# A change to a kernel

A Trainium2 kernel in Tile for eight cores. Each change is traced through the code before it is run; then its result is given, and at the end why.

## The inputs

From the reference program:

~~~python
D_MODEL = 1024
BATCH = 1
SEQ = 512
DEPTH = 2
HEAD_DIM = 64
N_GROUPS = D_MODEL // HEAD_DIM
N_MEM_HEADS = 4
N_MIX_HEADS = N_GROUPS - N_MEM_HEADS
D_MIX = N_MIX_HEADS * HEAD_DIM
D_MEM = N_MEM_HEADS * HEAD_DIM
CHUNK = 128
Q_BLOCK = 128
N_MEM_TOKENS = 256
D_FF = 4 * D_MODEL
N_A_LAYERS = DEPTH - DEPTH // 2
N_B_LAYERS = DEPTH // 2
DN_ALPHA = (2 * DEPTH) ** 0.25
DN_BETA = (8 * DEPTH) ** -0.25
LN_EPS = 1e-5
kernel_name = "yoco_gmlp_fox_memory_hybrid"
_drawn_inputs = setup_float32
def setup_float32(seed: int = 0) -> dict:
    key = jax.random.key(0)
    ks = jax.random.split(key, 20)
    f32 = jnp.float32
    d = D_MODEL
    nrm = lambda k, shp: jax.random.normal(k, shp, f32)
    x = nrm(ks[0], (BATCH, SEQ, d))
    mem = nrm(ks[1], (BATCH, N_MEM_TOKENS, d))
    a_w_in = nrm(ks[2], (N_A_LAYERS, d, 2 * D_MIX + D_MEM)) * d ** -0.5
    a_sgu_ln_g = 1.0 + 0.02 * nrm(ks[3], (N_A_LAYERS, D_MIX))
    a_sgu_ln_b = 0.02 * nrm(ks[4], (N_A_LAYERS, D_MIX))
    a_w_s = nrm(ks[5], (N_A_LAYERS, N_MIX_HEADS, CHUNK, CHUNK)) * (0.5 * CHUNK ** -0.5)
    a_b_s = 1.0 + 0.02 * nrm(ks[6], (N_A_LAYERS, N_MIX_HEADS, CHUNK))
    kv_wk = nrm(ks[7], (d, D_MIX)) * d ** -0.5
    kv_wv = nrm(ks[8], (d, D_MIX)) * d ** -0.5 * DN_BETA
    kv_wf = nrm(ks[9], (d, N_MIX_HEADS)) * d ** -0.5
    kv_w = jnp.concatenate([kv_wk, kv_wv, kv_wf], axis=-1)
    kv_b_f = jnp.linspace(1.0, 6.0, N_MIX_HEADS, dtype=f32) + 0.01 * nrm(ks[10], (N_MIX_HEADS,))
    b_w_q = nrm(ks[11], (N_B_LAYERS, d, D_MIX + D_MEM)) * d ** -0.5
    mk = nrm(ks[12], (DEPTH, d, D_MEM)) * d ** -0.5
    mv = nrm(ks[13], (DEPTH, d, D_MEM)) * d ** -0.5 * DN_BETA
    mem_w_kv = jnp.concatenate([mk, mv], axis=-1)
    w_o = nrm(ks[14], (DEPTH, D_MIX + D_MEM, d)) * (D_MIX + D_MEM) ** -0.5 * DN_BETA
    ln_g = 1.0 + 0.02 * nrm(ks[15], (DEPTH, 2, d))
    ln_b = 0.02 * nrm(ks[16], (DEPTH, 2, d))
    w_up = nrm(ks[17], (DEPTH, d, D_FF)) * d ** -0.5
    w_down = nrm(ks[18], (DEPTH, D_FF, d)) * D_FF ** -0.5 * DN_BETA
    return {"x": x, "mem": mem, "a_w_in": a_w_in, "a_sgu_ln_g": a_sgu_ln_g,
            "a_sgu_ln_b": a_sgu_ln_b, "a_w_s": a_w_s, "a_b_s": a_b_s,
            "kv_w": kv_w, "kv_b_f": kv_b_f, "b_w_q": b_w_q, "mem_w_kv": mem_w_kv,
            "w_o": w_o, "ln_g": ln_g, "ln_b": ln_b, "w_up": w_up, "w_down": w_down}
def setup_float32(seed=0):
    import zlib
    import numpy as np
    out = dict(_drawn_inputs(seed))
    spreads = {}
    factors = {'mem': 4.469, 'a_sgu_ln_g': 28.711, 'a_sgu_ln_b': 29.714, 'a_b_s': 8.0, 'mem_w_kv': 3.627}
    for name, (base, spread) in spreads.items():
        noise = np.random.default_rng([zlib.crc32(name.encode()), seed]).standard_normal(out[name].shape)
        drawn = base * np.exp(spread * noise) if base else spread * noise
        out[name] = __import__('jax').numpy.asarray(drawn.astype(out[name].dtype))
    for name, factor in factors.items():
        out[name] = (out[name] * factor).astype(out[name].dtype)
    return out
def setup_inputs():
    return {k: jnp.asarray(v).astype(jnp.bfloat16) for k, v in setup_float32(0).items()}
~~~

## The kernel

This version passes the check below.

~~~python
import concourse.bass as bass
from concourse import mybir
BF = mybir.dt.bfloat16
F32 = mybir.dt.float32
F32R = mybir.dt.float32r
AF = mybir.ActivationFunctionType
ALU = mybir.AluOpType
AX = mybir.AxisListType
GROUPS = [list(range(8))]
ALPHA = 4.0 ** 0.25
EPS = 1e-5
NEG = -1e30
def input_shard_spec():
    return {
        "w_up": (None, None, ("core_a", "core_b", "hbm")),
        "w_down": (None, ("core_a", "core_b", "hbm"), None),
    }
def kernel(tc, ins, outs):
    nc = tc.nc
    out = outs[0]
    with (
        tc.sbuf_pool(name="wts", bufs=1) as wp,
        tc.sbuf_pool(name="work", bufs=2) as sp,
        tc.psum_pool(name="psum", bufs=1) as pp,
        tc.manual_schedule(engines={mybir.EngineType.PE, mybir.EngineType.Activation, mybir.EngineType.DVE, mybir.EngineType.SP}),
    ):
        _body(tc, nc, ins, out, wp, sp, pp)
def _body(tc, nc, ins, out, wp, sp, pp):
    def mm_tile():
        return pp.tile([128, 512], F32, name="mm", tag="mm", bufs=4)
    def acc_tile():
        return pp.tile([128, 512], F32, name="acc", tag="acc", bufs=1)
    def sm_tile():
        return pp.tile([128, 512], F32, name="sm", tag="sm", bufs=1)
    def tr_tile():
        return pp.tile([128, 1024], BF, name="tr", tag="tr", bufs=2)
    def trf_tile():
        return pp.tile([128, 512], F32, name="trf", tag="tr", bufs=2)
    def exchange(kind, dst, src, stream):
        with tc.collective(replica_groups=GROUPS, shared_outs=[dst], sems=1, stream=stream) as cc:
            (recv,) = cc.sems
            if kind == "ag":
                inc = cc.remote_dma_broadcast_einops(dst, src, remote_sem=recv, repeat="R p f -> S p R f")
            else:
                inc = cc.remote_dma_broadcast_einops(dst, src, remote_sem=recv, rearrange="R p S f -> S p R f")
            cc.wait_inc(recv, inc, acquire=[dst])
    def after(later, earlier, sync):
        cls = mybir.DependencyClass.Sync if sync else mybir.DependencyClass.NoSync
        tc.add_manual_dep(later.ins, earlier.ins.name, mybir.DependencyInfo(cls, mybir.DependencyReason.DATA), reason="order")
    issued = []
    gate = []
    def load(dst, src):
        i = nc.sync.dma_start(out=dst, in_=src)
        if len(issued) >= 3:
            after(i, issued[-3], True)
        for g in gate:
            after(i, g, True)
        gate.clear()
        issued.append(i)
    apid = nc.scalar.partition_id()
    apair = apid // 2
    ahp = apid + apair
    vpid = nc.vector.partition_id()
    x_sb = wp.tile([128, 4, 1024], BF, name="x_sb", tag="xg11")
    for c in range(4):
        nc.sync.dma_start(out=x_sb[:, c], in_=ins["x"][0, c * 128:(c + 1) * 128, :])
    mem_sb = wp.tile([128, 2, 1024], BF, name="mem_sb", tag="rs_s0")
    nc.sync.dma_start(out=mem_sb[:], in_=ins["mem"][0].rearrange("(c p) d -> p c d", p=128))
    pid = nc.sync.partition_id()
    pair = pid // 2
    hp = pid + pair
    w_in = wp.tile([128, 8, 320], BF, name="w_in")
    a_w_in = ins["a_w_in"][0].rearrange("(k p) f -> p k f", p=128)
    nc.scalar.dma_start(out=w_in[:, :, 128:256], in_=a_w_in[:, :, bass.ds(ahp * 64 + 768, 128)])
    w_mem = []
    for l in range(2):
        wm = wp.tile([128, 8, 128], BF, name=f"w_mem{l}")
        w_mem.append(wm)
    def load_mem_w(l, go):
        mw = ins["mem_w_kv"][l].rearrange("(k p) f -> p k f", p=128)
        go(w_mem[l][:, :, 0:64], mw[:, :, bass.ds(pair * 64, 64)])
        go(w_mem[l][:, :, 64:128], mw[:, :, bass.ds(pair * 64 + 256, 64)])
    load_mem_w(0, lambda dst, src: issued.append(nc.sync.dma_start(out=dst, in_=src)))
    issued.append(nc.scalar.dma_start(out=w_in[:, :, 256:320], in_=a_w_in[:, :, bass.ds(apair * 64 + 1536, 64)]))
    issued.append(nc.scalar.dma_start(out=w_in[:, :, 0:128], in_=a_w_in[:, :, bass.ds(ahp * 64, 128)]))
    ws = wp.tile([128, 2, 128], BF, name="ws")
    nc.sync.dma_start(out=ws[:], in_=ins["a_w_s"][0, bass.ds(hp, 2)].rearrange("h t s -> t h s"))
    bet = wp.tile([128, 128], BF, name="bet")
    nc.sync.dma_start(out=bet[:], in_=ins["a_sgu_ln_b"][:, bass.ds(hp * 64, 128)].broadcast_to([128, 128]))
    rows = wp.tile([3, 128], BF, name="rows")
    nc.sync.dma_start(out=rows[0:2, :], in_=ins["a_b_s"][0, bass.ds(hp, 2), :])
    nc.sync.dma_start(out=rows[2:3, :], in_=ins["a_sgu_ln_g"][:, bass.ds(hp * 64, 128)])
    w_o, w_up, w_dn = [], [], []
    for l in range(2):
        w_o.append(wp.tile([128, 8, 1024], BF, name=f"w_o{l}"))
        w_up.append(wp.tile([128, 8, 512], BF, name=f"w_up{l}"))
        w_dn.append(wp.tile([128, 4, 1024], BF, name=f"w_dn{l}"))
    lnp_all = wp.tile([2, 4096], BF, name="lnp_all")
    lnp = [[lnp_all[:, (2 * l + i) * 1024:(2 * l + i + 1) * 1024] for i in range(2)] for l in range(2)]
    def load_wo(l):
        top = ins["w_o"][l, 0:768, :].rearrange("(p x) c -> x p c", x=192)
        bot = ins["w_o"][l, 768:1024, :].rearrange("(p x) c -> x p c", x=64)
        for p in range(0, 4, 2):
            load(w_o[l][:, 2 * p:2 * p + 4:2, :], top[0:128, p:p + 2])
        load(w_o[l][64:128, 1::2, :], top[128:192])
        load(w_o[l][0:64, 1::2, :], bot)
    def load_ln():
        nc.sync.dma_start(out=lnp_all[0:1, :], in_=ins["ln_g"].rearrange("l i d -> (l i d)").unsqueeze(0))
        nc.sync.dma_start(out=lnp_all[1:2, :], in_=ins["ln_b"].rearrange("l i d -> (l i d)").unsqueeze(0))
    def load_mlp(l):
        up = ins["w_up"][l].rearrange("(k p) f -> p k f", p=128)
        dn = ins["w_down"][l].rearrange("(k p) f -> p k f", p=128)
        return (lambda: [load(w_up[l][:, k:k + 2], up[:, k:k + 2]) for k in range(0, 8, 2)],
                lambda: [load(w_dn[l][:, k:k + 1], dn[:, k:k + 1]) for k in range(4)])
    b_f = wp.tile([128, 2], BF, name="b_f")
    w_q = wp.tile([128, 8, 192], BF, name="w_q")
    w_k = wp.tile([128, 8, 128], BF, name="w_k")
    w_v = wp.tile([128, 8, 130], BF, name="w_v")
    def load_qkv():
        bwq = ins["b_w_q"][0].rearrange("(k p) f -> p k f", p=128)
        kvw = ins["kv_w"].rearrange("(k p) f -> p k f", p=128)
        load(w_v[:, :, 0:128], kvw[:, :, bass.ds(hp * 64 + 768, 128)])
        load(w_v[:, :, 128:130], kvw[:, :, bass.ds(hp + 1536, 2)])
        load(b_f[:], ins["kv_b_f"][bass.ds(hp, 2)].unsqueeze(0).broadcast_to([128, 2]))
        load(w_q[:, :, 128:192], bwq[:, :, bass.ds(pair * 64 + 768, 64)])
        load(w_k[:], kvw[:, :, bass.ds(hp * 64, 128)])
        load(w_q[:, :, 0:128], bwq[:, :, bass.ds(hp * 64, 128)])
    ident = wp.tile([128, 128], BF, name="ident")
    nc.gpsimd.memset(ident[:], 0.0)
    nc.gpsimd.affine_select(out=ident[:], in_=ident[:], compare_op=ALU.not_equal, fill=1.0, base=0,
                            pattern=[[-1, 128]], channel_multiplier=1)
    keep = wp.tile([128, 128], BF, name="keep")
    nc.gpsimd.memset(keep[:], 1.0)
    nc.gpsimd.affine_select(out=keep[:], in_=keep[:], compare_op=ALU.is_ge, fill=0.0, base=0,
                            pattern=[[1, 128]], channel_multiplier=-1)
    cmask = wp.tile([128, 128], BF, name="cmask")
    nc.gpsimd.memset(cmask[:], 0.0)
    nc.gpsimd.affine_select(out=cmask[:], in_=cmask[:], compare_op=ALU.is_ge, fill=NEG, base=0,
                            pattern=[[-1, 128]], channel_multiplier=1)
    ones = wp.tile([128, 128], BF, name="ones")
    nc.vector.memset(ones[:], 1.0)
    mean_w = wp.tile([128, 1], BF, name="mean_w")
    nc.vector.memset(mean_w[:], 1.0 / 1024.0)
    eps_t = wp.tile([128, 1], F32, name="eps_t")
    nc.vector.memset(eps_t[:], EPS)
    zero_t = wp.tile([128, 1], F32, name="zero_t")
    nc.vector.memset(zero_t[:], 0.0)
    one_t = wp.tile([128, 1], F32, name="one_t")
    nc.vector.memset(one_t[:], 1.0)
    odd = wp.tile([128, 8], F32, name="odd")
    nc.vector.memset(odd[:, 0::2], 0.0)
    nc.vector.memset(odd[:, 1::2], 1.0)
    parv = wp.tile([128, 3], F32, name="parv")
    nc.vector.tensor_copy(parv[:, 2:3], odd[:, bass.ds(vpid, 1)])
    nc.vector.memset(parv[:, 1:2], 1.0)
    nc.vector.tensor_scalar(parv[:, 0:1], parv[:, 2:3], -1.0, 1.0, ALU.mult, ALU.add)
    sel = wp.tile([2, 128], BF, name="sel")
    nc.gpsimd.memset(sel[:], 1.0)
    nc.gpsimd.affine_select(out=sel[:], in_=sel[:], compare_op=ALU.is_ge, fill=0.0, base=0,
                            pattern=[[1, 128]], channel_multiplier=-64)
    nc.gpsimd.affine_select(out=sel[:], in_=sel[:], compare_op=ALU.is_ge, fill=0.0, base=63,
                            pattern=[[-1, 128]], channel_multiplier=64)
    nc.gpsimd.tensor_scalar(sel[:, 0:64], sel[:, 0:64], parv[0:2, 0:1], None, ALU.mult)
    share = wp.tile([128, 3, 64], BF, name="share")
    for e in range(3):
        nc.gpsimd.tensor_scalar(share[:, e], ones[:, 0:64], parv[:, e:e + 1], None, ALU.mult)
    idp = wp.tile([128, 128], BF, name="idp")
    nc.gpsimd.tensor_scalar(idp[:], ident[:], parv[:, 2:3], None, ALU.mult)
    nc.scalar.preload_act_table_set("gelu_apprx_tanh_and_others")
    def warm(t, n):
        for _ in range(n):
            nc.tensor.matmul(t[:, 384:512], ones[:], ones[:], start=True, stop=True)
    warm(sm_tile(), 16)
    xT = wp.tile([128, 8, 512], BF, name="xT")
    def transpose_rows(dst, src, c, other):
        tr = tr_tile()
        for k in range(8):
            nc.tensor.transpose(tr[:, k * 128:(k + 1) * 128], src[:, c, k * 128:(k + 1) * 128], ident[:])
        trv = tr[:].rearrange("p (k t) -> p k t", k=8)
        other(dst[:, 0:4, c * 128:(c + 1) * 128], trv[:, 0:4])
        nc.scalar.copy(dst[:, 4:8, c * 128:(c + 1) * 128], trv[:, 4:8])
    for c in range(4):
        transpose_rows(xT, x_sb, c, nc.vector.tensor_copy)
    z = mm_tile()
    zz = z[:].rearrange("p (c f) -> p c f", c=4)
    for c in range(4):
        for k in range(8):
            nc.tensor.matmul(zz[:, c], xT[:, k, c * 128:(c + 1) * 128], w_in[:, k, 128:256], start=(k == 0), stop=(k == 7))
    zv = wp.tile([128, 4, 128], BF, name="zv")
    gelus = []
    loc2 = wp.tile([128, 16], F32, name="loc2")
    lv = loc2[:].rearrange("p (s c e) -> p s c e", s=2, c=4)
    sq = wp.tile([128, 4, 128], BF, name="sq")
    for h in range(2):
        cs = slice(2 * h, 2 * h + 2)
        gelus.append(nc.scalar.activation(zv[:, cs], zz[:, cs], AF.Gelu_apprx_tanh))
        nc.vector.tensor_reduce(out=lv[:, 0, cs], in_=zv[:, cs].rearrange("p c (e d) -> p c e d", e=2), axis=AX.X, op=ALU.add)
        nc.vector.tensor_tensor(out=sq[:, cs], in0=zv[:, cs], in1=zv[:, cs], op=ALU.mult)
        nc.vector.tensor_reduce(out=lv[:, 1, cs], in_=sq[:, cs].rearrange("p c (e d) -> p c e d", e=2), axis=AX.X, op=ALU.add)
    loc = wp.tile([128, 8], F32, name="loc")
    l4 = loc2[:].rearrange("p (x e) -> p x e", e=2)
    located = nc.vector.scalar_tensor_tensor(loc[:], l4[:, :, 0], parv[:, 0:1], l4[:, :, 1], ALU.mult, ALU.add)
    stat = wp.tile([128, 8, 8], F32, name="stat")
    exchange("ag", stat[:], loc[:], "st")
    load_up0, load_dn0 = load_mlp(0)
    gate.append(located)
    load_wo(0)
    load_up0()
    load_ln()
    memT = wp.tile([128, 8, 256], BF, name="memT")
    for c in range(2):
        transpose_rows(memT, mem_sb, c, nc.scalar.copy)
    def mem_keys(l):
        mk = mm_tile()
        for k in range(8):
            nc.tensor.matmul(mk[0:64, 0:256], w_mem[l][:, k, 0:64], memT[:, k], start=(k == 0), stop=(k == 7))
        mkT = wp.tile([64, 256], F32R, name=f"mkT{l}")
        nc.vector.tensor_copy(mkT[:], mk[0:64, 0:256])
        return mkT
    def mem_values(l, evac):
        mv = mm_tile()
        for c in range(2):
            for k in range(8):
                nc.tensor.matmul(mv[:, c * 64:(c + 1) * 64], memT[:, k, c * 128:(c + 1) * 128], w_mem[l][:, k, 64:128],
                                 start=(k == 0), stop=(k == 7))
        mvs = wp.tile([128, 2, 64], BF, name=f"mv{l}")
        evac(mvs[:], mv[:, 0:128].rearrange("p (c d) -> p c d", c=2))
        return mvs
    q = mm_tile()
    for k in range(8):
        nc.tensor.matmul(q[0:64, :], w_in[:, k, 256:320], xT[:, k, :], start=(k == 0), stop=(k == 7))
    qmT0 = []
    for h in range(2):
        qm = wp.tile([64, 256], F32R, name=f"qmT0{h}")
        nc.scalar.mul(qm[:], q[0:64, 256 * h:256 * h + 256], 0.125)
        qmT0.append(qm)
    z = mm_tile()
    for k in range(8):
        nc.tensor.matmul(z[:], w_in[:, k, 0:128], xT[:, k, :], start=(k == 0), stop=(k == 7))
    uT = wp.tile([128, 512], BF, name="uT")
    gelus.append(nc.scalar.activation(uT[:], z[:], AF.Gelu_apprx_tanh))
    le_table = nc.scalar.preload_act_table_set("natural_log_exp_and_others")
    for g in gelus:
        after(le_table, g, False)
    def act_le(*args, **kw):
        i = nc.scalar.activation(*args, **kw)
        after(i, le_table, False)
        return i
    def rstd_of(dst, var):
        lnv = sp.tile([128, 32], F32, name="lnv", bufs=4)
        n, m = var.shape[0], var.shape[1]
        act_le(lnv[0:n, 0:m], var, AF.Ln, bias=eps_t[0:n])
        act_le(dst, lnv[0:n, 0:m], AF.Exp, scale=-0.5)
    def diag_of(den):
        n = den.shape[1]
        r = sp.tile([128, 2], F32, name="rden", bufs=4)
        nc.vector.reciprocal(r[:, 0:n], den)
        ds = []
        for i in range(n):
            d = sp.tile([128, 128], BF, name="diag", bufs=4)
            nc.vector.tensor_scalar(d[:], idp[:], r[:, i:i + 1], None, ALU.mult)
            ds.append(d)
        return ds
    class MemBlocks:
        def __init__(self, qmT, mkT, mvs, dst, start, stop, evac):
            self.qmT, self.mkT, self.mvs, self.dst, self.flags, self.evac = qmT, mkT, mvs, dst, (start, stop), evac
        def scores(self):
            self.s = mm_tile()
            self.sv = self.s[:].rearrange("p (b k) -> p b k", b=2)
            for b in range(2):
                nc.tensor.matmul(self.sv[:, b], self.qmT[:, b * 128:(b + 1) * 128], self.mkT[:], start=True, stop=True)
        def soft(self):
            nm = sp.tile([128, 2], F32, name="nm_m")
            nc.vector.tensor_reduce(out=nm[:], in_=self.sv, axis=AX.X, op=ALU.max, negate=True)
            self.p = sp.tile([128, 2, 256], BF, name="p_m")
            self.den = sp.tile([128, 2], F32, name="den_m")
            for b in range(2):
                act_le(self.p[:, b], self.sv[:, b], AF.Exp, bias=nm[:, b:b + 1], accum_out=self.den[:, b:b + 1])
        def turn(self):
            self.tr = trf_tile()
            for b, d in enumerate(diag_of(self.den[:])):
                for k in range(2):
                    nc.tensor.matmul(self.tr[:, k * 256 + b * 128:k * 256 + b * 128 + 128], self.p[:, b, k * 128:(k + 1) * 128], d[:],
                                     start=True, stop=True)
        def copy(self):
            self.pT = sp.tile([128, 512], BF, name="pT_m")
            self.evac(self.pT[:], self.tr[:])
        def weigh(self):
            start, stop = self.flags
            for k in range(2):
                nc.tensor.matmul(self.dst, self.mvs[:, k], self.pT[:, k * 256:(k + 1) * 256], start=(start and k == 0), stop=(stop and k == 1))
    wsT = wp.tile([128, 2, 128], BF, name="wsT")
    tr = tr_tile()
    for e in range(2):
        nc.tensor.transpose(tr[:, e * 128:(e + 1) * 128], ws[:, e], ident[:])
    nc.tensor.transpose(tr[:, 256:259], rows[:], ident[0:3, 0:3])
    for e in range(2):
        nc.vector.tensor_tensor(out=wsT[:, e], in0=tr[:, e * 128:(e + 1) * 128], in1=keep[:], op=ALU.mult)
    gam = wp.tile([128, 1], F32, name="gam")
    nc.vector.tensor_copy(gam[:], tr[:, 258:259])
    nc.vector.tensor_scalar(gam[0:64], gam[0:64], parv[0:64, 0:1], None, ALU.mult)
    nc.vector.tensor_scalar(bet[:, 0:64], bet[:, 0:64], parv[:, 0:1], None, ALU.mult)
    t1 = wp.tile([128, 8], F32, name="t1")
    nc.vector.tensor_reduce(out=t1[:], in_=stat[:].rearrange("p r x -> p x r"), axis=AX.X, op=ALU.add)
    nc.vector.tensor_scalar(t1[:], t1[:], 1.0 / 768.0, None, ALU.mult)
    mkT0 = mem_keys(0)
    m2 = wp.tile([128, 4], F32, name="m2")
    nc.vector.tensor_tensor(out=m2[:], in0=t1[:, 0:4], in1=t1[:, 0:4], op=ALU.mult)
    nc.vector.tensor_tensor(out=m2[:], in0=t1[:, 4:8], in1=m2[:], op=ALU.subtract)
    rs = wp.tile([128, 4], F32, name="rs")
    rstd_of(rs[:], m2[:])
    bt = acc_tile()
    mems = [MemBlocks(qmT0[h], mkT0, None, bt[0:64, 256 * h:256 * h + 256], False, h == 1, nc.scalar.copy) for h in range(2)]
    for m in mems:
        m.scores()
    mvs0 = mem_values(0, nc.scalar.copy)
    mems[0].mvs = mems[1].mvs = mvs0
    bt4 = bt[:].rearrange("p (c t) -> p c t", c=4)
    for e in range(2):
        nc.tensor.matmul(bt4[e * 64:(e + 1) * 64], bet[:, e * 64:(e + 1) * 64], wsT[:, e:e + 1].broadcast_to([128, 4, 128]),
                         start=True, stop=False)
    for e in range(2):
        nc.tensor.matmul(bt4[e * 64:(e + 1) * 64], sel[:, e * 64:(e + 1) * 64], rows[0:2].unsqueeze(1).broadcast_to([2, 4, 128]),
                         start=False, stop=(e == 1))
    mems[0].soft()
    mems[1].soft()
    zn = wp.tile([128, 4, 128], BF, name="zn")
    mp = mm_tile()
    def mix(h):
        for c in range(2 * h, 2 * h + 2):
            for e in range(2):
                nc.tensor.matmul(mp[e * 64:(e + 1) * 64, c * 128:(c + 1) * 128], zn[:, c, e * 64:(e + 1) * 64], wsT[:, e],
                                 start=True, stop=True)
    mems[0].turn()
    mems[0].copy()
    for c in range(2):
        nc.vector.tensor_scalar(zn[:, c], zv[:, c], t1[:, c:c + 1], rs[:, c:c + 1], ALU.subtract, ALU.mult)
    nc.gpsimd.tensor_scalar(uT[0:64, :], uT[0:64, :], parv[0:64, 0:1], parv[0:64, 2:3], ALU.mult, ALU.add)
    mems[1].turn()
    mems[0].weigh()
    mix(0)
    mems[1].copy()
    for c in range(2, 4):
        nc.vector.tensor_scalar(zn[:, c], zv[:, c], t1[:, c:c + 1], rs[:, c:c + 1], ALU.subtract, ALU.mult)
    mix(1)
    mems[1].weigh()
    sent = []
    bts = wp.tile([128, 512], F32, name="bts")
    mixr0 = []
    def send_mix(l, h, put):
        snd = wp.tile([128, 8, 32], BF, name=f"mixs{l}{h}")
        put(snd[:].rearrange("p s t -> p (s t)"))
        rcv = wp.tile([128, 8, 32], BF, name=f"mixr{l}{h}")
        exchange("aa", rcv[:], snd[:], f"mx{l}{h}")
        return rcv
    for h in range(2):
        hs = slice(256 * h, 256 * h + 256)
        nc.scalar.copy(bts[:, hs], bt[:, hs])
        tmp = sp.tile([128, 256], F32, name="tmp")
        nc.vector.scalar_tensor_tensor(tmp[:], mp[:, hs], gam[:], bts[:, hs], ALU.mult, ALU.add)
        mixr0.append(send_mix(0, h, lambda dst: sent.append(nc.vector.tensor_tensor(out=dst, in0=tmp[:], in1=uT[:, hs], op=ALU.mult))))
    gate.append(sent[1])
    load_mem_w(1, load)
    load_dn0()
    xres = []
    for h in range(2):
        xr = wp.tile([128, 8, 32], BF, name=f"xres{h}")
        nc.vector.tensor_copy(xr[:], xT[:, :, bass.ds(vpid * 32 + 256 * h, 32)])
        xres.append(xr)
    row_tiles = [[[wp.tile([2, 64], BF, name=f"row{l}{i}{h}") for h in range(2)] for i in range(2)] for l in range(2)]
    for row in [r for a in row_tiles for b in a for r in b]:
        nc.gpsimd.memset(row[:, 0:32], 0.0)
        nc.gpsimd.memset(row[:, 32:64], 1.0)
    def ln_a1(y, resid):
        yv = y[:, 0:256].rearrange("p (k t) -> p k t", k=8)
        vs = sp.tile([128, 8, 2, 32], BF, name="vs")
        nc.vector.scalar_tensor_tensor(vs[:, :, 0, :], resid, ALPHA, yv, ALU.mult, ALU.add)
        nc.vector.tensor_tensor(out=vs[:, :, 1, :], in0=vs[:, :, 0, :], in1=vs[:, :, 0, :], op=ALU.mult)
        return y, yv, resid, vs
    def ln_a2(state):
        y, yv, resid, vs = state
        st = y[0:1, 256:320]
        for k in range(8):
            nc.tensor.matmul(st, mean_w[:], vs[:, k].rearrange("p s t -> p (s t)"), start=(k == 0), stop=(k == 7))
        v = sp.tile([128, 8, 32], F32, name="ln_v")
        nc.vector.scalar_tensor_tensor(v[:], resid, ALPHA, yv, ALU.mult, ALU.add)
        return st, v
    def ln_a(y, resid):
        return ln_a2(ln_a1(y, resid))
    def ln_b(l, i, h, sv):
        st, v = sv
        mu2 = sp.tile([1, 32], F32, name="mu2")
        nc.scalar.square(mu2[:], st[0:1, 0:32])
        m2 = sp.tile([1, 32], F32, name="m2l")
        nc.vector.tensor_tensor(out=m2[:], in0=st[0:1, 32:64], in1=mu2[:], op=ALU.subtract)
        row = row_tiles[l][i][h]
        rstd_of(row[0:1, 0:32], m2[:])
        nc.vector.scalar_tensor_tensor(row[0:1, 32:64], st[0:1, 0:32], -1.0, row[0:1, 0:32], ALU.mult, ALU.mult)
        return l, i, h, row, v
    normed = []
    def ln_rows(state, tile=None):
        l, i, h, row, v = state
        ab = tile or sm_tile()
        for k in range(8):
            nc.tensor.matmul(ab[:, k * 64:(k + 1) * 64], lnp[l][i][:, k * 128:(k + 1) * 128], row[:], start=True, stop=True)
        return ab
    def ln_c(state, tok_major=False, ab=None):
        l, i, h, row, v = state
        ab = ab or ln_rows(state)
        abv = ab[:].rearrange("p (k s t) -> p k s t", k=8, s=2)
        t = sp.tile([128, 8, 32], F32, name="ln_t")
        nc.vector.tensor_tensor(out=t[:], in0=v[:], in1=abv[:, :, 0, :], op=ALU.mult)
        if tok_major:
            xo = wp.tile([128, 32, 8], BF, name=f"xo{l}{i}{h}")
            xv = xo[:].rearrange("p t k -> p k t")
        else:
            xo = wp.tile([128, 8, 32], BF, name=f"xo{l}{i}{h}")
            xv = xo[:]
        normed.append(nc.vector.tensor_tensor(out=xv, in0=t[:], in1=abv[:, :, 1, :], op=ALU.add))
        return xo, xv
    def gather_x(l, i, h, xo):
        g = wp.tile([128, 8, 256], BF, name=f"xg{l}{i}{h}", tag=f"xg{i}{h}")
        exchange("ag", g[:], xo[:].rearrange("p a b -> p (a b)"), f"xg{l}{i}{h}")
        return g
    def out_proj(l, h, rcv, y, fs=range(8)):
        for f in fs:
            for r in range(8):
                nc.tensor.matmul(y[:, f * 32:(f + 1) * 32], w_o[l][:, r, f * 128:(f + 1) * 128], rcv[:, r], start=(r == 0), stop=(r == 7))
    relus = []
    def mlp_steps(l, h, xg, ret):
        hT = sp.tile([128, 4, 256], BF, name="hT", bufs=2)
        for j in range(2):
            up = mm_tile()
            for f in range(2):
                n = 2 * j + f
                dst = up[:, f * 256:(f + 1) * 256]
                for k in range(8):
                    nc.tensor.matmul(dst, w_up[l][:, k, n * 128:(n + 1) * 128], xg[:, :, k, :], start=(k == 0), stop=(k == 7))
                rl = sp.tile([128, 256], BF, name="rl")
                relus.append(nc.scalar.activation(rl[:], dst, AF.Relu))
                nc.vector.tensor_tensor(out=hT[:, n], in0=rl[:], in1=rl[:], op=ALU.mult)
                yield
        snd = wp.tile([128, 8, 8, 32], BF, name=f"rs_s{l}{h}", tag=f"rs_s{h}")
        def down(dn, f, ks):
            for k in ks:
                nc.tensor.matmul(dn[:, (f % 2) * 256:(f % 2 + 1) * 256], w_dn[l][:, k, f * 128:(f + 1) * 128], hT[:, k], start=(k == 0), stop=(k == 3))
        def evac(dn, f):
            src = dn[:, (f % 2) * 256:(f % 2 + 1) * 256].rearrange("p (s t) -> p s t", s=8)
            if f % 2 == 0:
                nc.scalar.copy(snd[:, :, f, :], src)
            else:
                nc.vector.tensor_copy(snd[:, :, f, :], src)
        dns = [mm_tile() for _ in range(3)]
        for ks in ((0, 1), (2, 3)):
            for f in (0, 2, 4):
                down(dns[f // 2], f, ks)
        for f in (0, 2, 4):
            down(dns[f // 2], f + 1, range(4))
            evac(dns[f // 2], f)
            evac(dns[f // 2], f + 1)
            yield
        dn = mm_tile()
        for f in (6, 7):
            down(dn, f, range(4))
        evac(dn, 6)
        evac(dn, 7)
        rcv = wp.tile([128, 8, 256], BF, name=f"rs_r{l}{h}", tag=f"rs_r{h}")
        exchange("aa", rcv[:], snd[:].rearrange("p s k t -> p s (k t)"), f"rs{l}{h}")
        ret.append(rcv)
    def mlp_sum(rcv, y):
        for r in range(8):
            nc.tensor.matmul(y[:, 0:256], ident[:], rcv[:, r], start=(r == 0), stop=(r == 7))
    def steps(gen, n=99):
        for _ in range(n):
            if next(gen, gen) is gen:
                return
    x1g, x1 = [None] * 2, [None] * 2
    x2g, x2 = [None] * 2, [None] * 2
    def close_mix(state, xs, xgs, ab=None):
        xo, xs[state[2]] = ln_c(state, ab=ab)
        l, h = state[0], state[2]
        xgs[h] = gather_x(l, 0, h, xo)[:].rearrange("p r (k t) -> p r k t", k=8)
    def close_mlp(state, ab=None):
        xo, x2[state[2]] = ln_c(state, True, ab)
        x2g[state[2]] = gather_x(0, 1, state[2], xo)[:].rearrange("p r (t k) -> p (r t) k", k=8)
    y0, y1 = acc_tile(), mm_tile()
    out_proj(0, 0, mixr0[0], y0)
    sa0 = ln_a1(y0, xres[0][:])
    out_proj(0, 1, mixr0[1], y1, range(4))
    sv0 = ln_a2(sa0)
    out_proj(0, 1, mixr0[1], y1, range(4, 8))
    s0 = ln_b(0, 0, 0, sv0)
    sa = ln_a1(y1, xres[1][:])
    close_mix(s0, x1, x1g)
    sv1 = ln_a2(sa)
    s1 = ln_b(0, 0, 1, sv1)
    mkT1, mvs1 = mem_keys(1), mem_values(1, lambda dst, src: nc.vector.tensor_scalar(dst, src, parv[:, 2:3], None, ALU.mult))
    close_mix(s1, x1, x1g)
    gate.append(normed[-1])
    load_qkv()
    nc.gpsimd.tensor_scalar(w_v[:, :, 0:64], w_v[:, :, 0:64], parv[:, 0:1], None, ALU.mult)
    warm(y1, 12)
    rsr0 = []
    m0 = mlp_steps(0, 0, x1g[0], rsr0)
    steps(m0)
    m1 = mlp_steps(0, 1, x1g[1], rsr0)
    steps(m1, 1)
    gate.append(relus[-1])
    load_wo(1)
    steps(m1, 2)
    y = acc_tile()
    mlp_sum(rsr0[0], y)
    sv = ln_a(y, x1[0])
    s0 = ln_b(0, 1, 0, sv)
    steps(m1, 2)
    close_mlp(s0)
    steps(m1)
    kT = wp.tile([128, 512], BF, name="kT")
    vt = wp.tile([128, 4, 128], BF, name="vt")
    negc = wp.tile([128, 2, 512], F32, name="negc")
    class Proj:
        def __init__(self, h):
            self.h, self.xg = h, x2g[h]
            self.vp = None
        def v(self, c):
            if self.vp is None:
                self.vp = mm_tile()
            vpv = self.vp[:, 0:320].rearrange("p (c f) -> p c f", c=2)
            for k in range(8):
                nc.tensor.matmul(vpv[:, c, 0:130], self.xg[:, 128 * c:128 * c + 128, k], w_v[:, k], start=(k == 0), stop=(k == 7))
            if c == 0:
                return
            fl = sp.tile([128, 2, 2], F32, name="fl")
            nc.vector.tensor_tensor(out=fl[:], in0=vpv[:, :, 128:130], in1=b_f[:].unsqueeze(1).broadcast_to([128, 2, 2]), op=ALU.add)
            fa = sp.tile([128, 2, 2], F32, name="fa")
            nc.vector.scalar_tensor_tensor(fa[:], fl[:], -1.0, fl[:], ALU.mult, ALU.min)
            nc.scalar.copy(vt[:, 2 * self.h:2 * self.h + 2], vpv[:, :, 0:128])
            act_le(fa[:], fa[:], AF.Exp)
            act_le(fa[:], fa[:], AF.Ln, bias=one_t[:])
            self.fl, self.fa = fl, fa
        def decay(self):
            ls = sp.tile([128, 2, 2], F32, name="ls")
            nc.vector.scalar_tensor_tensor(ls[:], self.fl[:], 0.0, self.fa[:], ALU.min, ALU.subtract)
            self.lsx = sp.tile([128, 2, 4], BF, name="lsx")
            nc.vector.tensor_copy(self.lsx[:, :, 0:2], ls[:])
            nc.vector.tensor_tensor(out=self.lsx[:, :, 2:4], in0=ls[:], in1=self.lsx[:, :, 0:2], op=ALU.subtract)
        def project(self, w, m):
            p = mm_tile()
            for k in range(8):
                nc.tensor.matmul(p[0:m, 0:256], w[:, k], self.xg[:, :, k], start=(k == 0), stop=(k == 7))
            return p[0:m, 0:256]
        def qm(self):
            self.qmT = sp.tile([64, 256], F32R, name="qmT")
            nc.scalar.mul(self.qmT[:], self.project(w_q[:, :, 128:192], 64), 0.125)
        def k(self):
            self.kp = self.project(w_k, 128)
        def k_copy(self):
            nc.scalar.copy(kT[:, 256 * self.h:256 * self.h + 256], self.kp)
        def q(self):
            self.qT = sp.tile([128, 256], BF, name="qT")
            nc.scalar.mul(self.qT[:], self.project(w_q[:, :, 0:128], 128), 0.125)
        def cum(self):
            self.cb = cb = sm_tile()
            for e in range(2):
                for c in range(2):
                    todo = [(j, part) for j in range(c + 1) for part in range(2)]
                    for n, (j, part) in enumerate(todo):
                        nc.tensor.matmul(cb[:, e * 256 + c * 128:e * 256 + (c + 1) * 128],
                                         self.lsx[:, j, 2 * part + e:2 * part + e + 1].broadcast_to([128, 128]), keep[:] if j == c else ones[:],
                                         start=(n == 0), stop=(n == len(todo) - 1))
        def cum_copy(self):
            h = self.h
            for e in range(2):
                carry = zero_t[:] if h == 0 else negc[:, e, 255:256]
                dst, src = negc[:, e, 256 * h:256 * h + 256], self.cb[:, e * 256:(e + 1) * 256]
                if e == 0:
                    nc.vector.tensor_scalar(dst, src, -1.0, carry, ALU.mult, ALU.add)
                else:
                    nc.scalar.activation(dst, src, AF.Identity, scale=-1.0, bias=carry)
    class Unit:
        def __init__(self, h, b, e, qT, num, den, evac):
            self.nk, self.b, self.e, self.qT, self.evac = 2 * h + b + 1, b, e, qT, evac
            here = (slice(e * 64, (e + 1) * 64), slice(b * 128, (b + 1) * 128))
            self.sums = num[here], den[here]
        def scores(self):
            nk = self.nk * 128
            self.s = mm_tile()
            rows = slice(64 * self.e, 64 * self.e + 64)
            nc.tensor.matmul(self.s[:, 0:nk], self.qT[rows, self.b * 128:(self.b + 1) * 128], kT[rows, 0:nk], start=True, stop=False)
            nc.tensor.matmul(self.s[:, nk - 128:nk], ident[:], cmask[:], start=False, stop=True)
        def soft(self):
            nk = self.nk * 128
            sn = sp.tile([128, 512], F32, name="sn", bufs=3)
            nm = sp.tile([128, 1], F32, name="nm", bufs=4)
            nc.vector.tensor_tensor_reduce(out=sn[:, 0:nk], in0=self.s[:, 0:nk], in1=negc[:, self.e, 0:nk], scale=-1.0, scalar=3e38,
                                           op0=ALU.add, op1=ALU.min, accum_out=nm[:])
            self.p = sp.tile([128, 512], BF, name="p", bufs=4)
            act_le(self.p[:, 0:nk], sn[:, 0:nk], AF.Exp, bias=nm[:], scale=-1.0)
        def turn(self):
            self.tr = tr_tile()
            for k in range(self.nk):
                nc.tensor.transpose(self.tr[:, k * 128:(k + 1) * 128], self.p[:, k * 128:(k + 1) * 128], ident[:])
        def copy(self):
            self.pT = sp.tile([128, 512], BF, name="pT", bufs=3)
            self.evac(self.pT[:, 0:self.nk * 128], self.tr[:, 0:self.nk * 128])
        def weigh(self):
            for dst, w in zip(self.sums, (vt, None)):
                for k in range(self.nk):
                    lhsT = w[:, k, self.e * 64:(self.e + 1) * 64] if w is not None else share[:, self.e]
                    nc.tensor.matmul(dst, lhsT, self.pT[:, k * 128:(k + 1) * 128],
                                     start=(k == 0 and self.e == 1), stop=(k == self.nk - 1 and (self.e == 1 or self.b == 1)))
    class MemUnit(MemBlocks):
        def soft(self):
            nm = sp.tile([128, 2], F32, name="nm_m")
            nc.vector.tensor_reduce(out=nm[:], in_=self.sv, axis=AX.X, op=ALU.max, negate=True)
            self.p = sp.tile([128, 2, 256], BF, name="p_m")
            for b in range(2):
                act_le(self.p[:, b], self.sv[:, b], AF.Exp, bias=nm[:, b:b + 1])
        def turn(self):
            self.tr = tr_tile()
            for b in range(2):
                for k in range(2):
                    nc.tensor.transpose(self.tr[:, k * 256 + b * 128:k * 256 + b * 128 + 128], self.p[:, b, k * 128:(k + 1) * 128], ident[:])
        def copy(self):
            self.pT = sp.tile([128, 512], BF, name="pT_m")
            self.evac(self.pT[:], self.tr[:, 0:512])
        def weigh(self):
            for i, dst in enumerate(self.dst):
                for k in range(2):
                    nc.tensor.matmul(dst, self.mvs[:, k] if i == 0 else share[:, 2], self.pT[:, k * 256:(k + 1) * 256],
                                     start=(k == 0), stop=False)
    def evac_both(dst, src):
        n = src.shape[1] // 2
        nc.vector.tensor_copy(dst[:, 0:n], src[:, 0:n])
        nc.scalar.copy(dst[:, n:], src[:, n:])
    mixr1, x3, x3g, rsr1 = [], [None] * 2, [None] * 2, []
    def attention(num, mem, pr, fill):
        h = pr.h
        den = mm_tile()
        mem.dst = num[0:64, 0:256], den[0:64, 0:256]
        evacs = [nc.scalar.copy, nc.vector.tensor_copy, nc.scalar.copy, nc.vector.tensor_copy, evac_both]
        units = [mem] + [Unit(h, b, e, pr.qT, num, den, evacs[2 * b + e + 1]) for b in range(2) for e in range(2)]
        fill = list(fill)
        n = len(units)
        units[1].scores()
        units[2].scores()
        for t in range(1, n + 3):
            c = t - 2
            early = c in (0, 2)
            if early:
                units[c].copy()
            if t < n:
                units[t].soft()
            if t + 2 < n:
                units[t + 2].scores()
            if 0 <= c < n and not early:
                units[c].copy()
            if t - 1 < n:
                units[t - 1].turn()
            if fill:
                fill.pop(0)()
            if 0 <= t - 3 < n:
                units[t - 3].weigh()
        for f in fill:
            f()
        r = sp.tile([128, 256], F32, name="rden1")
        act_le(r[:], den[:, 0:256], AF.Ln)
        act_le(r[:], r[:], AF.Exp, scale=-1.0)
        mixr1.append(send_mix(1, h, lambda dst: nc.vector.tensor_tensor(out=dst, in0=num[:, 0:256], in1=r[:], op=ALU.mult)))
    def mem_of(pr):
        m = MemUnit(pr.qmT, mkT1, mvs1, None, True, False, nc.scalar.copy)
        m.scores()
        return m
    pr0 = Proj(0)
    pr0.v(0)
    pr0.v(1)
    pr0.qm()
    pr0.decay()
    mem0 = mem_of(pr0)
    y = mm_tile()
    mlp_sum(rsr0[1], y)
    sa = ln_a1(y, x1[1])
    pr0.k()
    sv = ln_a2(sa)
    pr0.cum()
    state = ln_b(0, 1, 1, sv)
    pr0.k_copy()
    pr0.q()
    pr0.cum_copy()
    close_mlp(state, ln_rows(state, mm_tile()))
    load_up1, load_dn1 = load_mlp(1)
    gate.append(normed[-1])
    load_up1()
    load_dn1()
    mem0.soft()
    pr1 = Proj(1)
    spare = sm_tile()
    later = []
    av = acc_tile()
    attention(av, mem0, pr0, [
        lambda: warm(spare, 8),
        lambda: pr1.v(0),
        lambda: pr1.v(1),
        lambda: (pr1.qm(), pr1.decay()),
        lambda: (pr1.k(), pr1.k_copy()),
        lambda: (pr1.q(), pr1.cum(), pr1.cum_copy()),
        lambda: later.append(mem_of(pr1)),
    ])
    mem1 = later.pop()
    mem1.soft()
    av = acc_tile()
    y = mm_tile()
    spare1 = sm_tile()
    attention(av, mem1, pr1, [
        lambda: warm(spare1, 6),
        lambda: (out_proj(1, 0, mixr1[0], y), later.append(ln_a1(y, x2[0]))),
        lambda: later.append(ln_b(1, 0, 0, ln_a2(later.pop()))),
        lambda: warm(y, 4),
        lambda: close_mix(later[0], x3, x3g, ln_rows(later[0])),
        lambda: warm(y, 4),
    ])
    m0 = mlp_steps(1, 0, x3g[0], rsr1)
    steps(m0, 2)
    y = acc_tile()
    out_proj(1, 1, mixr1[1], y)
    s1 = ln_b(1, 0, 1, ln_a(y, x2[1]))
    steps(m0, 2)
    close_mix(s1, x3, x3g)
    steps(m0)
    m1 = mlp_steps(1, 1, x3g[1], rsr1)
    def finish(h, xo):
        tr = tr_tile()
        for q in range(4):
            for g in range(2):
                nc.tensor.transpose(tr[32 * q:32 * q + 32, g * 128:(g + 1) * 128], xo[:, 2 * q + g], ident[:])
        fin = sp.tile([128, 256], BF, name="fin")
        nc.vector.tensor_copy(fin[:], tr[:, 0:256])
        fg = wp.tile([128, 8, 256], BF, name=f"fin{h}", tag=f"xg1{h}")
        exchange("ag", fg[:], fin[:], f"fin{h}")
        for q in range(4):
            dst = out[0, 256 * h:256 * h + 256, q * 256:(q + 1) * 256].rearrange("(r t) f -> t r f", r=8)
            eng = nc.sync if q % 2 == 0 else nc.scalar
            eng.dma_start(out=dst, in_=fg[32 * q:32 * q + 32])
    steps(m1, 4)
    y = acc_tile()
    mlp_sum(rsr1[0], y)
    s0 = ln_b(1, 1, 0, ln_a(y, x3[0]))
    steps(m1, 1)
    xo0, _ = ln_c(s0)
    steps(m1)
    finish(0, xo0)
    y = acc_tile()
    warm(y, 12)
    mlp_sum(rsr1[1], y)
    s1 = ln_b(1, 1, 1, ln_a(y, x3[1]))
    xo1, _ = ln_c(s1)
    finish(1, xo1)
~~~

## The check

Each version is built for the chip and then run in the instruction-level simulator with its race detector on. The run must end, and the outputs must be finite and agree with the reference within bounds. A version can fail by a data race, a semaphore race, a deadlock, NaN or inf, wrong values, a read of memory that it has not written, or a refusal by the build. The simulator fills memory that was never written with NaN and refuses most reads of bytes that still belong to an earlier tile. Tile gives a tile its slot at its first write; tiles of one tag take their slots in the order in which the code first writes them, while other ready work may be reordered; a deadlock over slots is found when the kernel is built.

## Change 1, to the kernel above

~~~diff
--- before.py
+++ after.py
@@ -95,8 +95,9 @@
         w_o.append(wp.tile([128, 8, 1024], BF, name=f"w_o{l}"))
         w_up.append(wp.tile([128, 8, 512], BF, name=f"w_up{l}"))
         w_dn.append(wp.tile([128, 4, 1024], BF, name=f"w_dn{l}"))
-    lnp_all = wp.tile([2, 4096], BF, name="lnp_all")
-    lnp = [[lnp_all[:, (2 * l + i) * 1024:(2 * l + i + 1) * 1024] for i in range(2)] for l in range(2)]
+    lnp_all = wp.tile([2, 2, 1024], BF, name="lnp_all")
+    lnp = [[lnp_all[:, l]] for l in range(2)]
+    gb = wp.tile([128, 2, 2, 256], BF, name="gb")
     def load_wo(l):
         top = ins["w_o"][l, 0:768, :].rearrange("(p x) c -> x p c", x=192)
         bot = ins["w_o"][l, 768:1024, :].rearrange("(p x) c -> x p c", x=64)
@@ -105,8 +106,10 @@
         load(w_o[l][64:128, 1::2, :], top[128:192])
         load(w_o[l][0:64, 1::2, :], bot)
     def load_ln():
-        nc.sync.dma_start(out=lnp_all[0:1, :], in_=ins["ln_g"].rearrange("l i d -> (l i d)").unsqueeze(0))
-        nc.sync.dma_start(out=lnp_all[1:2, :], in_=ins["ln_b"].rearrange("l i d -> (l i d)").unsqueeze(0))
+        for n, name in enumerate(("ln_g", "ln_b")):
+            nc.sync.dma_start(out=lnp_all[n:n + 1], in_=ins[name][:, 0, :].unsqueeze(0))
+            for q in range(4):
+                nc.sync.dma_start(out=gb[32 * q:32 * q + 32, :, n], in_=ins[name][:, 1, 256 * q:256 * q + 256].unsqueeze(0).broadcast_to([32, 2, 256]))
     def load_mlp(l):
         up = ins["w_up"][l].rearrange("(k p) f -> p k f", p=128)
         dn = ins["w_down"][l].rearrange("(k p) f -> p k f", p=128)
@@ -166,6 +169,16 @@
         nc.gpsimd.tensor_scalar(share[:, e], ones[:, 0:64], parv[:, e:e + 1], None, ALU.mult)
     idp = wp.tile([128, 128], BF, name="idp")
     nc.gpsimd.tensor_scalar(idp[:], ident[:], parv[:, 2:3], None, ALU.mult)
+    al = wp.tile([128, 2, 128], BF, name="al")
+    for n, a in enumerate((1.4140625, ALPHA - 1.4140625)):
+        nc.gpsimd.tensor_scalar(al[:, n], ident[:], a, None, ALU.mult)
+    blk = wp.tile([128, 128], F32, name="blk")
+    nc.gpsimd.memset(blk[:], 0.0)
+    for d in range(-96, 97, 32):
+        nc.gpsimd.affine_select(out=blk[:], in_=blk[:], compare_op=ALU.not_equal, fill=1.0 / 1024.0, base=d,
+                                pattern=[[-1, 128]], channel_multiplier=1)
+    zero_b = wp.tile([1, 1], BF, name="zero_b")
+    nc.gpsimd.memset(zero_b[:], 0.0)
     nc.scalar.preload_act_table_set("gelu_apprx_tanh_and_others")
     def warm(t, n):
         for _ in range(n):
@@ -440,36 +453,69 @@
                 relus.append(nc.scalar.activation(rl[:], dst, AF.Relu))
                 nc.vector.tensor_tensor(out=hT[:, n], in0=rl[:], in1=rl[:], op=ALU.mult)
                 yield
-        snd = wp.tile([128, 8, 8, 32], BF, name=f"rs_s{l}{h}", tag=f"rs_s{h}")
-        def down(dn, f, ks):
+        snd = wp.tile([128, 2, 8, 4, 32], BF, name=f"rs_s{l}{h}", tag=f"rs_s{h}")
+        rcv = wp.tile([128, 2, 8, 128], BF, name=f"rs_r{l}{h}", tag=f"rs_r{h}")
+        blocks = (0, 2, 4, 6, 1, 3, 5, 7)
+        def down(dn, i, ks):
+            f = blocks[i]
             for k in ks:
-                nc.tensor.matmul(dn[:, (f % 2) * 256:(f % 2 + 1) * 256], w_dn[l][:, k, f * 128:(f + 1) * 128], hT[:, k], start=(k == 0), stop=(k == 3))
-        def evac(dn, f):
-            src = dn[:, (f % 2) * 256:(f % 2 + 1) * 256].rearrange("p (s t) -> p s t", s=8)
-            if f % 2 == 0:
-                nc.scalar.copy(snd[:, :, f, :], src)
+                nc.tensor.matmul(dn[:, (i % 2) * 256:(i % 2 + 1) * 256], w_dn[l][:, k, f * 128:(f + 1) * 128], hT[:, k], start=(k == 0), stop=(k == 3))
+        def evac(dn, i):
+            src = dn[:, (i % 2) * 256:(i % 2 + 1) * 256].rearrange("p (s t) -> p s t", s=8)
+            if i % 2 == 0:
+                nc.scalar.copy(snd[:, i // 4, :, i % 4, :], src)
             else:
-                nc.vector.tensor_copy(snd[:, :, f, :], src)
+                nc.vector.tensor_copy(snd[:, i // 4, :, i % 4, :], src)
+        def send(g):
+            exchange("aa", rcv[:, g], snd[:, g].rearrange("p s k t -> p s (k t)"), f"rs{l}{h}{g}")
         dns = [mm_tile() for _ in range(3)]
         for ks in ((0, 1), (2, 3)):
-            for f in (0, 2, 4):
-                down(dns[f // 2], f, ks)
-        for f in (0, 2, 4):
-            down(dns[f // 2], f + 1, range(4))
-            evac(dns[f // 2], f)
-            evac(dns[f // 2], f + 1)
+            for i in (0, 2, 4):
+                down(dns[i // 2], i, ks)
+        for i in (0, 2, 4):
+            down(dns[i // 2], i + 1, range(4))
+            evac(dns[i // 2], i)
+            evac(dns[i // 2], i + 1)
+            if i == 2:
+                send(0)
             yield
         dn = mm_tile()
-        for f in (6, 7):
-            down(dn, f, range(4))
+        for i in (6, 7):
+            down(dn, i, range(4))
         evac(dn, 6)
         evac(dn, 7)
-        rcv = wp.tile([128, 8, 256], BF, name=f"rs_r{l}{h}", tag=f"rs_r{h}")
-        exchange("aa", rcv[:], snd[:].rearrange("p s k t -> p s (k t)"), f"rs{l}{h}")
+        send(1)
         ret.append(rcv)
-    def mlp_sum(rcv, y):
+    def mlp_resid(y, xr):
+        nc.tensor.matmul(y[:, 0:256], ones[0:1, :], zero_b[:].broadcast_to([1, 256]), start=True, stop=False)
+        for g in range(2):
+            for n in range(2):
+                nc.tensor.matmul(y[:, g * 128:(g + 1) * 128], xr[:, g], al[:, n], start=False, stop=False)
+    def mlp_sum(y, rcv, g):
         for r in range(8):
-            nc.tensor.matmul(y[:, 0:256], ident[:], rcv[:, r], start=(r == 0), stop=(r == 7))
+            nc.tensor.matmul(y[:, g * 128:(g + 1) * 128], rcv[:, g, r], ident[:], start=False, stop=(g == 1 and r == 7))
+    def mlp_stats(y):
+        s2 = sp.tile([128, 2], F32, name="s2")
+        nc.vector.tensor_reduce(out=s2[:, 0:1], in_=y[:, 0:256], axis=AX.X, op=ALU.add)
+        junk = sp.tile([128, 256], BF, name="junk")
+        nc.scalar.activation(junk[:], y[:, 0:256], AF.Square, accum_out=s2[:, 1:2])
+        return y, s2
+    def mlp_norm(l, state):
+        y, s2 = state
+        st = y[:, 256:258]
+        nc.tensor.matmul(st, blk[:], s2[:], start=True, stop=True)
+        mu = sp.tile([128, 1], F32, name="mu")
+        nc.vector.tensor_copy(mu[:], st[:, 0:1])
+        nvar = sp.tile([128, 1], F32, name="nvar")
+        nc.vector.scalar_tensor_tensor(nvar[:], mu[:], mu[:], st[:, 1:2], ALU.mult, ALU.subtract)
+        rstd = sp.tile([128, 1], F32, name="rstd")
+        act_le(rstd[:], nvar[:], AF.Ln, scale=-1.0, bias=eps_t[:])
+        act_le(rstd[:], rstd[:], AF.Exp, scale=-0.5)
+        u = sp.tile([128, 256], F32, name="ln_u")
+        nc.vector.scalar_tensor_tensor(u[:], y[:, 0:256], mu[:], gb[:, l, 0], ALU.subtract, ALU.mult)
+        o = sp.tile([128, 256], BF, name="ln_o")
+        normed.append(nc.vector.scalar_tensor_tensor(o[:], u[:], rstd[:], gb[:, l, 1], ALU.mult, ALU.add))
+        return o
     def steps(gen, n=99):
         for _ in range(n):
             if next(gen, gen) is gen:
@@ -477,12 +523,20 @@
     x1g, x1 = [None] * 2, [None] * 2
     x2g, x2 = [None] * 2, [None] * 2
     def close_mix(state, xs, xgs, ab=None):
-        xo, xs[state[2]] = ln_c(state, ab=ab)
+        xo, _ = ln_c(state, ab=ab)
         l, h = state[0], state[2]
         xgs[h] = gather_x(l, 0, h, xo)[:].rearrange("p r (k t) -> p r k t", k=8)
-    def close_mlp(state, ab=None):
-        xo, x2[state[2]] = ln_c(state, True, ab)
-        x2g[state[2]] = gather_x(0, 1, state[2], xo)[:].rearrange("p r (t k) -> p (r t) k", k=8)
+        xr = wp.tile([128, 2, 128], BF, name=f"xr{l}{h}")
+        nc.gpsimd.tensor_copy(xr[:].rearrange("p g (q t) -> p q g t", q=4), xo[:].rearrange("p (q g) t -> p q g t", g=2))
+        xs[h] = xr
+    def close_mlp(h, o):
+        tr = tr_tile()
+        for g in range(2):
+            nc.tensor.transpose(tr[:, g * 128:(g + 1) * 128], o[:, g * 128:(g + 1) * 128], ident[:])
+        xo = wp.tile([128, 32, 8], BF, name=f"xo01{h}")
+        nc.vector.tensor_copy(xo[:].rearrange("p t (q g) -> p g q t", g=2), tr[:, 0:256].rearrange("p (g q t) -> p g q t", g=2, q=4))
+        x2[h] = xo[:].rearrange("p t k -> p k t")
+        x2g[h] = gather_x(0, 1, h, xo)[:].rearrange("p r (t k) -> p (r t) k", k=8)
     y0, y1 = acc_tile(), mm_tile()
     out_proj(0, 0, mixr0[0], y0)
     sa0 = ln_a1(y0, xres[0][:])
@@ -509,11 +563,14 @@
     load_wo(1)
     steps(m1, 2)
     y = acc_tile()
-    mlp_sum(rsr0[0], y)
-    sv = ln_a(y, x1[0])
-    s0 = ln_b(0, 1, 0, sv)
-    steps(m1, 2)
-    close_mlp(s0)
+    mlp_resid(y, x1[0])
+    mlp_sum(y, rsr0[0], 0)
+    mlp_sum(y, rsr0[0], 1)
+    st = mlp_stats(y)
+    steps(m1, 1)
+    o = mlp_norm(0, st)
+    steps(m1, 1)
+    close_mlp(0, o)
     steps(m1)
     kT = wp.tile([128, 512], BF, name="kT")
     vt = wp.tile([128, 4, 128], BF, name="vt")
@@ -678,16 +735,17 @@
     pr0.decay()
     mem0 = mem_of(pr0)
     y = mm_tile()
-    mlp_sum(rsr0[1], y)
-    sa = ln_a1(y, x1[1])
+    mlp_resid(y, x1[1])
+    mlp_sum(y, rsr0[1], 0)
+    mlp_sum(y, rsr0[1], 1)
+    st = mlp_stats(y)
     pr0.k()
-    sv = ln_a2(sa)
+    o = mlp_norm(0, st)
     pr0.cum()
-    state = ln_b(0, 1, 1, sv)
     pr0.k_copy()
+    close_mlp(1, o)
     pr0.q()
     pr0.cum_copy()
-    close_mlp(state, ln_rows(state, mm_tile()))
     load_up1, load_dn1 = load_mlp(1)
     gate.append(normed[-1])
     load_up1()
@@ -728,30 +786,29 @@
     close_mix(s1, x3, x3g)
     steps(m0)
     m1 = mlp_steps(1, 1, x3g[1], rsr1)
-    def finish(h, xo):
-        tr = tr_tile()
-        for q in range(4):
-            for g in range(2):
-                nc.tensor.transpose(tr[32 * q:32 * q + 32, g * 128:(g + 1) * 128], xo[:, 2 * q + g], ident[:])
-        fin = sp.tile([128, 256], BF, name="fin")
-        nc.vector.tensor_copy(fin[:], tr[:, 0:256])
+    def finish(h, o):
         fg = wp.tile([128, 8, 256], BF, name=f"fin{h}", tag=f"xg1{h}")
-        exchange("ag", fg[:], fin[:], f"fin{h}")
-        for q in range(4):
-            dst = out[0, 256 * h:256 * h + 256, q * 256:(q + 1) * 256].rearrange("(r t) f -> t r f", r=8)
-            eng = nc.sync if q % 2 == 0 else nc.scalar
-            eng.dma_start(out=dst, in_=fg[32 * q:32 * q + 32])
+        for p in range(2):
+            ps = slice(64 * p, 64 * p + 64)
+            exchange("ag", fg[ps], o[ps], f"fin{h}{p}")
+            for q in (2 * p, 2 * p + 1):
+                dst = out[0, 256 * h:256 * h + 256, q * 256:(q + 1) * 256].rearrange("(r t) f -> t r f", r=8)
+                eng = nc.sync if q % 2 == 0 else nc.scalar
+                eng.dma_start(out=dst, in_=fg[32 * q:32 * q + 32])
     steps(m1, 4)
     y = acc_tile()
-    mlp_sum(rsr1[0], y)
-    s0 = ln_b(1, 1, 0, ln_a(y, x3[0]))
+    mlp_resid(y, x3[0])
+    mlp_sum(y, rsr1[0], 0)
+    mlp_sum(y, rsr1[0], 1)
+    st = mlp_stats(y)
     steps(m1, 1)
-    xo0, _ = ln_c(s0)
+    o = mlp_norm(1, st)
     steps(m1)
-    finish(0, xo0)
+    finish(0, o)
     y = acc_tile()
-    warm(y, 12)
-    mlp_sum(rsr1[1], y)
-    s1 = ln_b(1, 1, 1, ln_a(y, x3[1]))
-    xo1, _ = ln_c(s1)
-    finish(1, xo1)
+    mlp_resid(y, x3[1])
+    warm(mm_tile(), 8)
+    mlp_sum(y, rsr1[1], 0)
+    warm(mm_tile(), 8)
+    mlp_sum(y, rsr1[1], 1)
+    finish(1, mlp_norm(1, mlp_stats(y)))
~~~

### Trace

1. Hunks in diff order.
 - `lnp_all` becomes [2,2,1024]. `gb` [128,2,2,256] is new. `load_ln` issues ten DMAs.
 - `al`, `blk`, `zero_b` are new constants written by Pool.
 - `snd`/`rcv` are split by g, `blocks` permutes f, and there are two exchanges per half on streams `rs{l}{h}{g}`.
 - `mlp_resid`, `mlp_sum`, `mlp_stats`, `mlp_norm` replace `ln_a`/`ln_b`/`ln_c` for i=1. They add sp tags `s2`, `junk`, `mu`, `nvar`, `rstd`, `ln_u`, `ln_o`.
 - `close_mix` adds `xr{l}{h}`, and `close_mlp` transposes `o` through `tr`.
 - The call sites in layer 0, `pr0` and the tail are reordered. `finish` sends two 64-partition halves and drops `fin`.

2. LN parameters. `lnp_all[n:n + 1]` is [1,2,1024], and `ins[name][:, 0, :].unsqueeze(0)` is (1,2,1024). `lnp[l]` has only index 0. Does any caller still ask for i=1? Remaining `ln_b` calls are (0,0,0), (0,0,1), (1,0,0), (1,0,1), so no. `gb[32q:32q+32, :, n]` is [32,2,256] from columns 256q..256q+255, and q=0..3 fills all 128 partitions for both n before `gb[:, l, 0]` is read.

3. Constants. 1.4140625 = 181/128 is exact in bf16, and the second term 0.000151 completes ALPHA. `blk` fills where p - j + d = 0 for d = -96..96 step 32, so exactly equal residues mod 32 are filled. Rows are (q,t) with 32 tokens, so each column sums the four q of one token, times 1/1024. Correct.

4. Block layout. `blocks[i]`: i=0 gives f=0, g=0, q=0; i=3 gives f=6, g=0, q=3; i=4 gives f=1, g=1, q=0; i=7 gives f=7, g=1, q=3. So f = 2q+g. `snd[:, i // 4, :, i % 4, :]` matches. Does `send(0)` go before i=3 is evacuated? At loop value i=2, `evac(dns[1], 2)` and `evac(dns[1], 3)` precede it, so all of g=0 is written. `send(1)` follows evacs 4..7. Both g halves of `rcv` are written before `mlp_sum` reads them, as RAW dependences.

5. Sums. `rcv[:, g, r]` is [128,(q t)=128] as lhsT against `ident`, so the output row is (q,t) and the column g*128+p. The residual: `xr` copies k=(q g) to [g,(q t)], the same map. `gb` columns 256q+g*128+p agree with f*128+p.

6. PSUM bits. The zero matmul with start=True covers y[:,0:256] on all partitions. By the Trainium skill's PSUM page, `first_mm` clears the bank's bits and sets the written columns. Every later matmul into 0:256 has start=False and adds. Does the `st` matmul at columns 256:258 with start=True harm the sum? It clears bits, not data, and no accumulation follows. In the tail, `warm(mm_tile(), 8)` uses another slot, hence another bank, so it does not clear the open group in `acc`.

7. Operands. `blk` and `s2` are both F32. `nvar` reads `mu` from SBUF and `st[:, 1:2]` from PSUM, one PSUM tensor. `u` reads y from PSUM, and `gb` and `mu` from SBUF. Pool touches only SBUF in `xr`, `al`, `blk`. `accum_out` is F32. mu*mu - E is -var; `scale=-1.0, bias=eps_t` gives Ln(var+eps), then Exp(-0.5).

8. Ordering and slots. `mlp_stats` reads the bank from DVE and ACT; Tile serialises two engines on one bank. In the `pr0` section the live mm tiles are `mem0.s`, y and `kp`. y ends at `mlp_norm`, and `k_copy` precedes `pr0.q()`. Four slots suffice. In layer 0, `m1` stands at yield 3; one step ends `up`, and the next takes three mm slots, while y is in `acc`. `close_mlp` uses one `tr` slot, freed by its own copy. The tail's `acc_tile` waits for `mlp_norm(1, st)` reads, which precede it. No cycle.

9. `close_mlp`: transposing o[:, g*128..] gives [p,(q t)], and the copy lands at k=(q g) of `xo[t,k]`. The following `gather_x` layout is (t k), as before. `x2[h]` is [128,8,32], as `ln_a1` needs. In `finish`, partitions 64p..64p+63 hold q=2p,2p+1, and each out DMA reads 32 rows that its half received.

10. SBUF space. Growth: gb 2048, al 512, blk 512, zero_b 32, xr 2048, ln_u 2048, junk 1024, ln_o 1024, s2/mu/nvar/rstd 256. Removed: lnp_all 4096, xo11 pair 1024, fin 1024. Net +3360 bytes. The total is close to the limit, so it is added up per partition with 32-byte rounding.
 - Weights: w_in 5120, w_mem 4096, ws+bet+rows 1024, w_o 32768, w_up 16384, w_dn 16384, lnp_all 4096, gb 2048, b_f 32, w_q/w_k/w_v 7200. Sum 89152.
 - Exchange tags: xg11 8192 (set by `x_sb`), the other three xg 12288, rs_s and rs_r 16384. Sum 36864; running 126016.
 - Constants: ident/keep/cmask/ones 1024, six small 192, sel/share/idp 896, al/blk/zero_b 1056. Running 129184.
 - Activations: xT 8192, memT 4096, zv+sq 2048, loc2+loc 96, stat 256, mkT 2048, mv 512, qmT0 2048, uT 1024, wsT 512, gam/t1/m2/rs 128, zn 1024, bts 2048, mixs+mixr 4096, xres 1024, rows of LN 1024, xo 3072, xr 2048, kT 1024, vt 1024, negc 4096. Sum 41440; wts total 170624.

11. Work pool: lnv 512, rden 128, diag 1024, nm_m+den_m 128, p_m 2048, pT_m 2048, tmp 2048, vs 2048, ln_v 2048, mu2+m2l 512, ln_t 2048, hT 4096, rl 1024, fl/fa/ls/lsx 256, qmT 2048, qT 1024, sn 6144, nm 128, p 4096, pT 3072, rden1 2048, s2 64, junk 1024, mu/nvar/rstd 192, ln_u 2048, ln_o 1024. Sum 42880. Total 213504. The Trainium skill's SBUF page gives 224 KiB less 16 KiB of descriptor scratch, 212992 bytes. The new total is 512 bytes above; the old one, 210144, was 2848 below. If small tiles were not rounded to 32 bytes, about 900 bytes would return and the version would fit by roughly 390. The rounding of tiles to 32 bytes per partition is a documented property of the pools, so the sum stands with it, on a thin margin.

12. Weighing. The arithmetic, layouts, PSUM bits and slot order all close. The one finding is space: +3360 bytes against 2848 free. It would be met at build time, before any run. The excess is small and depends on the rounding and on a limit given as approximate, so the forecast is a refusal by the build with moderate confidence; should it fit, the riskiest access is the open accumulation in y, opened by the zero matmul with `start=True, stop=False`.

Verdict before the run: the build refuses it (chance of passing: 46 in 100).

### Result

The version was refused by the build.

~~~text
ValueError: Not enough space for pool "work" with 41.875 kb per partition, max_allocated=0 in MemoryType.SB. There was 41.21875 kb per partition left
Pool allocated at kernel.py:28
~~~

## Trying a fix

Step 11 found it. Its 42880 bytes are the message's 41.875 kb for pool "work"; 41.21875 kb, 42208 bytes, were left, so 672 are missing, not 512. A repair must free those; `ln_u`, written and read only by DVE inside `mlp_norm`, can drop its second 1024-byte buffer.

~~~diff
--- before.py
+++ after.py
@@ -512,5 +512,5 @@
         act_le(rstd[:], nvar[:], AF.Ln, scale=-1.0, bias=eps_t[:])
         act_le(rstd[:], rstd[:], AF.Exp, scale=-0.5)
-        u = sp.tile([128, 256], F32, name="ln_u")
+        u = sp.tile([128, 256], F32, name="ln_u", bufs=1)
         nc.vector.scalar_tensor_tensor(u[:], y[:, 0:256], mu[:], gb[:, l, 0], ALU.subtract, ALU.mult)
         o = sp.tile([128, 256], BF, name="ln_o")
~~~

Pool "work" falls from 42880 to 41856 bytes, 352 below the 42208 left. The next `ln_u` write follows the previous read in DVE's own order, so the single slot adds no cycle. What the build had hidden remains a risk: six more exchanges, the 64-partition halves in `finish`, and the long accumulation in y. The layouts and slot order hold, so passing is likely. Chance of passing: 80 in 100.

The patched version passed the check.

The run confirms that dropping one `ln_u` buffer makes the pools fit and that nothing hidden behind the refusal fails the check; the patched version was not run on a chip. The patch cures the fault. It gives up the second buffer of `ln_u` but no overlap, since DVE alone writes and reads it. `bufs=1` on both `junk` and `ln_o` would free 1024 bytes too. `junk` is written only by ACT and never read, but the next write of `ln_o` would then wait for the transposes or the exchange that read it.

## Why change 1 failed

Too little SBUF. A pool tag costs `bufs` times its largest tile, each tile padded to 32 bytes per partition. The padding rule comes from the pools' description; the limit comes from the message.

Before the change `work` held 39552 bytes with 42240 left to it, so 2688 were spare. The change adds 32 net to `wts` and 3328 net to `work`, where `bufs=2` doubles every new temporary.

On a chip. The build refuses this version, so no program exists and nothing reaches a chip.

The trace in hindsight. The forecast was right, and by the right cause. Steps 10 and 11 decided it: the net +3360 and the `work` sum recount exactly.

Step 11 is false in "The new total is 512 bytes above; the old one, 210144, was 2848 below". With 42208 left and `wts` at 170624, 212832 bytes are usable, not 212992, so the old room was 2688. Step 12 repeats the slip in "2848 free". Step 11's "would fit by roughly 390" should be about 228. What takes the other 160 bytes is not printed.

The result settles the doubt about rounding and the limit. The patched version's run supports steps 2 to 9.

To carry over. When a change adds tiles to pools that already nearly fill SBUF, add up every tag as `bufs` times its largest tile, padded to 32 bytes per partition, for both pools, and treat the 208 KiB limit as approximate. A new temporary in a `bufs=2` pool costs twice its size unless it shares a tag or sets its own `bufs`.
